# A change to a kernel

A Trainium2 kernel in Tile for eight cores. Each change is traced through the code before it is run; then its result is given, and at the end why.

## The inputs

From the reference program:

~~~python
D_MODEL = 2048
BATCH = 1
SEQ = 1024
DEPTH = 2
CHUNK = 64
D_MIX = D_MODEL
POOL_WINDOWS = (2, 4, 8, 16)
A_WIDTH = D_MIX // 4
A_GROUP = A_WIDTH // len(POOL_WINDOWS)
B_WIDTH = D_MIX // 2
B_HEAD_DIM = 64
B_HEADS = B_WIDTH // B_HEAD_DIM
B_KV_HEADS = 2
B_WINDOW = 128
B_WINDOW_CHUNKS = B_WINDOW // CHUNK
ROPE_THETA = 500000.0
ROPE_DIM = B_HEAD_DIM // 4
C_WIDTH = D_MIX - A_WIDTH - B_WIDTH
C_HEAD_DIM = 64
C_HEADS = C_WIDTH // C_HEAD_DIM
C_LEFT_CHUNKS = 8
C_BAND_CHUNKS = C_LEFT_CHUNKS + 1
C_MAX_REL = 128
SPLIT_SIZES = (A_WIDTH, A_WIDTH,
               B_WIDTH, B_KV_HEADS * B_HEAD_DIM, B_KV_HEADS * B_HEAD_DIM, B_WIDTH,
               C_WIDTH, C_WIDTH, C_WIDTH, C_WIDTH)
D_IN = sum(SPLIT_SIZES)
VALUE_SLOTS = (0, 4, 8)
DEEPNORM_ALPHA = (2.0 * DEPTH) ** 0.25
DEEPNORM_BETA = (8.0 * DEPTH) ** -0.25
LN_EPS = 1e-5
NEG_INF = -1e30
kernel_name = "hybrid_pool_swa_chunkrel_deepnorm"
_drawn_inputs = setup_float32
def setup_float32(seed: int = 0) -> dict:
    key = jax.random.key(0)
    ks = jax.random.split(key, 9)
    x = jax.random.normal(ks[0], (BATCH, SEQ, D_MODEL), jnp.float32)
    col_scale = []
    for i, s in enumerate(SPLIT_SIZES):
        col_scale.append(np.full((s,), DEEPNORM_BETA if i in VALUE_SLOTS else 1.0, np.float32))
    col_scale = jnp.asarray(np.concatenate(col_scale))
    w_in = jax.random.normal(ks[1], (DEPTH, D_MODEL, D_IN), jnp.float32) * (D_MODEL ** -0.5) * col_scale
    a_group_w = jax.random.normal(ks[2], (DEPTH, len(POOL_WINDOWS), A_GROUP, A_GROUP), jnp.float32) * (A_GROUP ** -0.5)
    a_scale = 1.0 + 0.1 * jax.random.normal(ks[3], (DEPTH, A_WIDTH), jnp.float32)
    b_sinks = 0.5 * jax.random.normal(ks[4], (DEPTH, B_HEADS), jnp.float32)
    c_rel_bias = 0.5 * jax.random.normal(ks[5], (DEPTH, C_HEADS, 2 * C_MAX_REL + 1), jnp.float32)
    w_out = jax.random.normal(ks[6], (DEPTH, D_MIX, D_MODEL), jnp.float32) * (D_MIX ** -0.5) * DEEPNORM_BETA
    ln_gain = 1.0 + 0.05 * jax.random.normal(ks[7], (DEPTH, D_MODEL), jnp.float32)
    ln_bias = 0.02 * jax.random.normal(ks[8], (DEPTH, D_MODEL), jnp.float32)
    return {"x": x, "w_in": w_in, "a_group_w": a_group_w, "a_scale": a_scale,
            "b_sinks": b_sinks, "c_rel_bias": c_rel_bias, "w_out": w_out,
            "ln_gain": ln_gain, "ln_bias": ln_bias}
def setup_float32(seed=0):
    import zlib
    import numpy as np
    out = dict(_drawn_inputs(seed))
    spreads = {}
    factors = {'a_scale': 8.0, 'b_sinks': 8.0, 'c_rel_bias': 8.0}
    for name, (base, spread) in spreads.items():
        noise = np.random.default_rng([zlib.crc32(name.encode()), seed]).standard_normal(out[name].shape)
        drawn = base * np.exp(spread * noise) if base else spread * noise
        out[name] = __import__('jax').numpy.asarray(drawn.astype(out[name].dtype))
    for name, factor in factors.items():
        out[name] = (out[name] * factor).astype(out[name].dtype)
    return out
def setup_inputs():
    return {k: jnp.asarray(v).astype(jnp.bfloat16) for k, v in setup_float32(0).items()}
~~~

## The kernel

This version passes the check below.

~~~python
import math
import ml_dtypes
import numpy as np
import concourse.bass as bass
import concourse.tile as tile
from concourse import mybir
BF = mybir.dt.bfloat16
F32 = mybir.dt.float32
ALU = mybir.AluOpType
AF = mybir.ActivationFunctionType
AX = mybir.AxisListType
GROUPS = [list(range(8))]
ALPHA = (2.0 * 2) ** 0.25
EPS = 1e-5
NEG = -1e30
def input_shard_spec():
    every = ("core_a", "core_b", "hbm")
    return {
        "a_group_w": (None, ("core_a", "core_b"), None, "hbm"),
        "a_scale": (None, every),
        "b_sinks": (None, every),
        "c_rel_bias": (None, every, None),
    }
def _bf(a):
    return np.ascontiguousarray(a.astype(ml_dtypes.bfloat16))
def _consts():
    ident = np.eye(128, dtype=np.float32)
    anti = ident[::-1]
    rot = np.zeros((128, 128), np.float32)
    for h in (0, 64):
        for d in range(8):
            rot[h + d + 8, h + d] = -1.0
            rot[h + d, h + d + 8] = 1.0
    inv = 500000.0 ** (-np.arange(8, dtype=np.float64) / 8)
    ang = np.arange(1024, dtype=np.float64)[None, :] * inv[:, None]
    cos = np.ones((128, 1024))
    sin = np.zeros((128, 1024))
    for h in (0, 64):
        for o in (0, 8):
            cos[h + o : h + o + 8] = np.cos(ang)
            sin[h + o : h + o + 8] = np.sin(ang)
    mats = np.concatenate([ident, anti, rot], axis=1)
    trig = np.concatenate([cos, sin], axis=1)
    bands = np.zeros((8, 128, 384), np.float32)
    for core in range(8):
        w = (2, 4, 8, 16)[core // 2]
        for t in range(128):
            for s in range(max(0, t - w + 1), t + 1):
                bands[core, s, t] += 1.0 / w
                bands[core, s, 256 + t] += 1.0 / min(t + 1, w)
            for s in range(t - w + 1, 0):
                bands[core, 128 + s, 128 + t] += 1.0 / w
            bands[core, t, t] -= 1.0
            bands[core, t, 256 + t] -= 1.0
    return _bf(mats), _bf(trig), _bf(bands)
def kernel(tc: tile.TileContext, ins: dict, outs: list) -> None:
    nc = tc.nc
    x, w_in, w_out = ins["x"], ins["w_in"], ins["w_out"]
    out = outs[0]
    pid = nc.partition_id()
    mats_np, trig_np, bands_np = _consts()
    mats_d = nc.inline_tensor(mats_np, name="mats_c")
    trig_d = nc.inline_tensor(trig_np, name="trig_c")
    bands_d = nc.inline_tensor(bands_np, name="bands_c")
    from contextlib import ExitStack
    es = ExitStack()
    with es:
        cst = es.enter_context(tc.sbuf_pool(name="cst", bufs=1))
        big = es.enter_context(tc.sbuf_pool(name="big", bufs=1))
        att = es.enter_context(tc.sbuf_pool(name="att", bufs=2))
        sml = es.enter_context(tc.sbuf_pool(name="sml", bufs=4))
        ps = es.enter_context(tc.psum_pool(name="ps", bufs=2))
        dram = es.enter_context(tc.tile_pool(name="dram", bufs=1, space=bass.MemoryType.DRAM))
        mats = cst.tile([128, 384], BF, name="mats")
        nc.sync.dma_start(out=mats[:], in_=mats_d[:, :])
        ident, anti, rot = mats[:, 0:128], mats[:, 128:256], mats[:, 256:384]
        bands = cst.tile([128, 384], BF, name="bands")
        nc.scalar.dma_start(out=bands[:], in_=bands_d[bass.ds(pid, 1), :, :].rearrange("o p c -> p (o c)"))
        GW = []
        for l in range(2):
            gw = cst.tile([128, 64], BF, name=f"gw{l}")
            nc.scalar.dma_start(out=gw[:], in_=ins["a_group_w"][l, 0, :, :])
            asc = cst.tile([128, 64], BF, name=f"asc{l}")
            nc.scalar.dma_start(out=asc[:], in_=ins["a_scale"][l, :].partition_broadcast(128))
            GW.append((gw, asc))
        gbr = cst.tile([64, 128], BF, name="gbr")
        for l in range(2):
            for i, n in enumerate(("ln_gain", "ln_bias")):
                nc.scalar.dma_start(
                    out=gbr[l * 32 + i * 16 : l * 32 + i * 16 + 16, :],
                    in_=ins[n][l, :].rearrange("(j p) -> j p", p=128),
                )
        sink = cst.tile([128, 2], BF, name="sink")
        relc = cst.tile([128, 4], BF, name="relc")
        for l in range(2):
            for h in range(2):
                nc.scalar.dma_start(
                    out=sink[h * 64 : (h + 1) * 64, l : l + 1],
                    in_=ins["b_sinks"][l, h : h + 1].partition_broadcast(64),
                )
            nc.scalar.dma_start(out=relc[:, 2 * l : 2 * l + 1], in_=ins["c_rel_bias"][l, 0, 129:257].rearrange("(p o) -> p o", o=1))
            nc.scalar.dma_start(out=relc[:, 2 * l + 1 : 2 * l + 2], in_=ins["c_rel_bias"][l, 0, 1:129].rearrange("(p o) -> p o", o=1))
        xr = []
        for rb in range(4):
            t = big.tile([128, 2048], BF, name=f"xr{rb}", tag=("wo6_0", "wo6_1", "wo7_0", "wo7_1")[rb])
            nc.sync.dma_start(out=t[:], in_=x[0, rb * 128 : (rb + 1) * 128, :])
            xr.append(t)
        def load_w(l, order=("cqk", "av", "cv", "gac", "bq", "bkv", "gb"), res=None):
            segs = {
                "cqk": [(3328 + pid * 64, 64, 0), (3840 + pid * 64, 64, 64)],
                "cv": [(4352 + pid * 64, 64, 0)],
                "bq": [(1024 + pid * 128, 128, 0)],
                "bkv": [(2048 + (pid // 4) * 64, 64, 0), (2176 + (pid // 4) * 64, 64, 64)],
                "gac": [(4864 + pid * 64, 64, 0), (512 + pid * 64, 64, 64)],
                "gb": [(2304 + pid * 128, 128, 0)],
                "av": [((pid // 2) * 128, 128, 0)],
            }
            res = {} if res is None else res
            for n in order:
                t = big.tile([128, 16, 128], BF, name="w_" + n)
                for off, width, dst in segs[n]:
                    nc.sync.dma_start(
                        out=t[:, :, dst : dst + width],
                        in_=w_in[l, :, bass.ds(off, width)].rearrange("(k p) c -> p k c", p=128),
                    )
                res[n] = t
            return res
        W0 = load_w(0, order=("cqk",))
        xown_r = big.tile([128, 2048], BF, name="xown_r", tag="wo5_1")
        for h in range(2):
            nc.sync.dma_start(
                out=xown_r[h * 64 : (h + 1) * 64, :], in_=x[0, bass.ds(pid * 64 + 512 * h, 64), :]
            )
        load_w(0, ("av", "cv", "gac"), W0)
        trig = cst.tile([128, 2048], BF, name="trig")
        nc.sync.dma_start(out=trig[:], in_=trig_d[:, :])
        load_w(0, ("bq", "bkv", "gb"), W0)
        def load_wout(l):
            res = []
            for r in range(8):
                t = big.tile([128, 2048], BF, name=f"wo{r}_0", tag=f"wo{r}_0")
                nc.sync.dma_start(out=t[:], in_=w_out[l, 512 + r * 128 : 640 + r * 128, :])
                u = big.tile([128, 2048], BF, name=f"wo{r}_1", tag=f"wo{r}_1")
                nc.sync.dma_start(out=u[0:64, :], in_=w_out[l, 1536 + r * 64 : 1600 + r * 64, :])
                nc.sync.dma_start(out=u[64:128, :], in_=w_out[l, r * 64 : 64 + r * 64, :])
                res.append((t, u))
            return res
        WO = load_wout(0)
        ones = cst.tile([128, 128], BF, name="ones")
        nc.vector.memset(ones[:], 1.0 / 2048)
        qB = [cst.tile([128, 8, 2, 64], BF, name=f"qB{i}") for i in range(2)]
        qC = [cst.tile([128, 512], BF, name=f"qC{i}") for i in range(2)]
        kB = cst.tile([128, 64 + 1024], BF, name="kB")
        kvb = cst.tile([128, 64 + 1024], BF, name="kvb")
        kC = cst.tile([128, 1024], BF, name="kC")
        vB = [cst.tile([128, 8, 192], BF, name=f"vB{i}") for i in range(2)]
        vC = cst.tile([128, 8, 192], BF, name="vC")
        for i in range(2):
            nc.gpsimd.memset(qB[i][64:128, :, :, :], 0.0)
            nc.gpsimd.memset(qC[i][64:128, :], 0.0)
            nc.gpsimd.memset(vB[i][:], 0.0)
        nc.gpsimd.memset(kB[64:128, :], 0.0)
        nc.gpsimd.memset(kB[0:64, 0:64], 0.0)
        nc.gpsimd.memset(kvb[:, 0:64], 0.0)
        nc.gpsimd.memset(kC[64:128, :], 0.0)
        nc.gpsimd.memset(vC[:, :, 64:128], 0.0)
        flip = [0]
        def evac(o, i):
            flip[0] ^= 1
            if flip[0]:
                nc.vector.tensor_copy(o, i)
            else:
                nc.scalar.copy(o, i)
        xT = [big.tile([128, 8, 16, 64], BF, name=f"xT{h}") for h in range(2)]
        for rb in range(4):
            for k0 in (0, 8):
                tp = ps.tile([128, 8, 128], BF, name="tp", tag="tp")
                for k in range(8):
                    nc.tensor.transpose(tp[:, k, :], xr[rb][:, (k0 + k) * 128 : (k0 + k + 1) * 128], ident)
                evac(
                    xT[0][:, 2 * rb : 2 * rb + 2, k0 : k0 + 8, :].rearrange("p r k t -> p k r t"),
                    tp[:].rearrange("p k (r t) -> p k r t", r=2),
                )
        def gather(dst, src):
            with tc.collective(replica_groups=GROUPS, shared_outs=[dst], sems=1) as cc:
                (recv,) = cc.sems
                inc = cc.remote_dma_broadcast_einops(dst, src, remote_sem=recv, repeat="R p f -> S p R f")
                cc.wait_inc(recv, inc, acquire=[dst])
        def alltoall(dst, src):
            with tc.collective(replica_groups=GROUPS, shared_outs=[dst], sems=1) as cc:
                (recv,) = cc.sems
                inc = cc.remote_dma_broadcast_einops(dst, src, remote_sem=recv, rearrange="R p S f -> S p R f")
                cc.wait_inc(recv, inc, acquire=[dst])
        def own_x():
            xown = [att.tile([128, 16, 64], BF, name=f"xown{h}") for h in range(2)]
            for k0 in (0, 8):
                tp = ps.tile([128, 8, 128], BF, name="tp", tag="tp")
                for k in range(8):
                    nc.tensor.transpose(tp[:, k, :], xown_r[:, (k0 + k) * 128 : (k0 + k + 1) * 128], ident)
                for h in (1, 0):
                    evac(xown[h][:, k0 : k0 + 8, :], tp[:, :, h * 64 : (h + 1) * 64])
            gather(xT[1][:].rearrange("p r k t -> p r (k t)"), xown[1][:].rearrange("p k t -> p (k t)"))
            return xown
        gbT = cst.tile([128, 64], BF, name="gbT")
        def prep_ln():
            tp = ps.tile([128, 64], BF, name="tpg", tag="tp")
            nc.tensor.transpose(tp[:], gbr[:], ident[0:64, 0:64])
            nc.vector.tensor_copy(gbT[:], tp[:])
        def prep_fold(l, W):
            gws = cst.tile([128, 64], BF, name=f"gws{l}")
            nc.vector.tensor_mul(gws[:], GW[l][0][:], GW[l][1][:])
            avT = att.tile([128, 16, 128], BF, name="avT", tag="z", bufs=1)
            for k0 in (0, 8):
                tp = ps.tile([128, 8, 128], BF, name="tp", tag="tp")
                for k in range(8):
                    nc.tensor.transpose(tp[:, k, :], W["av"][:, k0 + k, :], ident)
                evac(avT[:, k0 : k0 + 8, :], tp[:])
            for k0 in (0, 8):
                tp = ps.tile([128, 8, 64], F32, name="tpf", tag="tp")
                for k in range(8):
                    nc.tensor.matmul(tp[:, k, :], lhsT=avT[:, k0 + k, :], rhs=gws[:], start=True, stop=True)
                evac(W["cv"][:, k0 : k0 + 8, 64:128], tp[:])
        def prep_bias():
            ext = att.tile([1, 2, 768], BF, name="ext", tag="th", bufs=1)
            tp = ps.tile([1, 512], F32, name="tpb", tag="tp")
            for i in range(4):
                nc.tensor.matmul(tp[:, i * 128 : (i + 1) * 128], lhsT=relc[:, i : i + 1], rhs=anti, start=True, stop=True)
            nc.vector.tensor_copy(ext[:, :, 511:767], tp[:].rearrange("p (l u) -> p l u", l=2))
            nc.vector.tensor_copy(ext[:, :, 0:511], ext[:, :, 511:512].to_broadcast([1, 2, 511]))
            dext = dram.tile([1, 2, 768], BF, name="dext")
            nc.scalar.dma_start(out=dext[:, :, 0:767], in_=ext[:, :, 0:767])
            return dext
        def prep_bias2(dext):
            res = []
            for l in range(2):
                g = att.tile([128, 640], BF, name="gtoep", tag="P", bufs=3)
                src = dext[:, l, :]
                src = bass.AP(src.tensor, src.offset, [[1, 128], [1, 640]])
                nc.scalar.dma_start(out=g[:], in_=src)
                biasC = cst.tile([128, 640], BF, name=f"biasC{l}")
                for a, b in ((0, 512), (512, 640)):
                    tb = ps.tile([128, 512], F32, name="tpb2", tag="tp")
                    nc.tensor.matmul(tb[:, 0 : b - a], lhsT=anti, rhs=g[:, a:b], start=True, stop=True)
                    nc.vector.tensor_scalar(biasC[:, a:b], tb[:, 0 : b - a], 8.0, None, op0=ALU.mult)
                nc.gpsimd.memset(biasC[64:128, 0:64], NEG)
                nc.gpsimd.memset(biasC[0:64, 576:640], NEG)
                sk = cst.tile([128, 2], F32, name=f"sk{l}")
                nc.vector.tensor_copy(sk[:, 0:1], sink[:, l : l + 1])
                nc.vector.tensor_scalar(sk[:, 1:2], sink[:, l : l + 1], 8.0, None, op0=ALU.mult)
                res.append((biasC, sk))
            return res
        last = {}
        def inproj_tile(w, h):
            p = ps.tile([128, 512], F32, name="mm", tag="mm")
            for k in range(16):
                last["mm"] = nc.tensor.matmul(p[:], lhsT=w[:, k, :], rhs=xT[h][:, :, k, :], start=(k == 0), stop=(k == 15))
            return p
        def gate(w, h, name):
            p = inproj_tile(w, h)
            th = att.tile([128, 512], F32, name="th", tag="th", bufs=1)
            nc.scalar.activation(th[:], p[:], AF.Tanh, scale=0.5)
            g = att.tile([128, 512], BF, name=name)
            nc.vector.scalar_tensor_tensor(g[:], th[:], 1.0, p[:], op0=ALU.add, op1=ALU.mult)
            return g
        def in_cqk(W, h):
            sl = slice(h * 512, (h + 1) * 512)
            p = inproj_tile(W["cqk"], h)
            nc.scalar.copy(qC[h][0:64, :], p[0:64, :])
            nc.vector.tensor_copy(kC[0:64, sl], p[64:128, :])
        def in_cv(W, h):
            p = inproj_tile(W["cv"], h)
            vt = att.tile([128, 512], BF, name="vt", tag="vt")
            nc.scalar.copy(vt[:], p[:])
            tp = ps.tile([128, 4, 128], BF, name="tpv", tag="tp")
            for b in range(4):
                nc.tensor.transpose(tp[:, b, :], vt[:, b * 128 : (b + 1) * 128], ident)
            nc.vector.tensor_copy(vC[:, 4 * h : 4 * h + 4, 0:64], tp[:, :, 0:64])
            nc.vector.tensor_copy(vC[:, 4 * h : 4 * h + 4, 128:192], tp[:, :, 64:128])
        def in_bkv(W, h):
            cos, sin = trig[:, h * 512 : (h + 1) * 512], trig[:, 1024 + h * 512 : 1024 + (h + 1) * 512]
            p = inproj_tile(W["bkv"], h)
            ksl = slice(64 + h * 512, 64 + (h + 1) * 512)
            nc.scalar.copy(kvb[:, ksl], p[:])
            pr = ps.tile([128, 512], F32, name="tpr", tag="tp")
            nc.tensor.matmul(pr[:], lhsT=rot, rhs=kvb[:, ksl], start=True, stop=True)
            t1 = att.tile([64, 512], BF, name="t1k", tag="t1")
            nc.vector.tensor_mul(t1[:], pr[0:64, :], sin[0:64, :])
            t2 = att.tile([64, 512], BF, name="t2k", tag="t2")
            nc.vector.tensor_mul(t2[:], kvb[0:64, ksl], cos[0:64, :])
            nc.vector.tensor_add(kB[0:64, ksl], t1[:], t2[:])
            tp = ps.tile([128, 8, 128], BF, name="tp", tag="tp")
            for c in range(8):
                c0 = (8 * h + c) * 64
                nc.tensor.transpose(tp[:, c, :], kvb[:, c0 : c0 + 128], ident)
            nc.vector.tensor_copy(vB[h][:, :, 64:128], tp[:, :, 64:128])
        def in_bq(W, h):
            cos, sin = trig[:, h * 512 : (h + 1) * 512], trig[:, 1024 + h * 512 : 1024 + (h + 1) * 512]
            p = inproj_tile(W["bq"], h)
            qb = att.tile([128, 512], BF, name="qb", tag="vt")
            nc.scalar.copy(qb[:], p[:])
            pr = ps.tile([128, 512], F32, name="tpr", tag="tp")
            nc.tensor.matmul(pr[:], lhsT=rot, rhs=qb[:], start=True, stop=True)
            t1 = att.tile([128, 512], BF, name="t1q", tag="t1")
            nc.vector.tensor_mul(t1[:], pr[:], sin)
            t2 = att.tile([128, 512], BF, name="t2q", tag="t2")
            nc.vector.tensor_mul(t2[:], qb[:], cos)
            for hh in range(2):
                hs = slice(hh * 64, hh * 64 + 64)
                nc.vector.tensor_add(
                    qB[h][0:64, :, hh, :],
                    t1[hs, :].rearrange("p (c t) -> p c t", t=64),
                    t2[hs, :].rearrange("p (c t) -> p c t", t=64),
                )
        def inproj(W, h):
            in_cqk(W, h)
            in_cv(W, h)
            gac = gate(W["gac"], h, "gac")
            in_bq(W, h)
            in_bkv(W, h)
            gb = gate(W["gb"], h, "gb")
            return gac, gb
        def c_unit(h, b, biasC, gac, mixs):
            gb_ = 4 * h + b
            nk = min(5, gb_ + 1)
            n = nk * 128
            k0 = (gb_ + 1 - nk) * 128
            sc = ps.tile([128, 1024], F32, name="sc", tag="sc")
            q = qC[h][:, b * 128 : (b + 1) * 128]
            for a in range(0, n, 512):
                e = min(n, a + 512)
                nc.tensor.matmul(sc[:, a:e], lhsT=q, rhs=kC[:, k0 + a : k0 + e], start=True, stop=True)
            s = sc
            m = sml.tile([128, 1], F32, name="m")
            nc.vector.tensor_tensor_reduce(
                s[:, 0:n], sc[:, 0:n], biasC[:, 640 - n : 640], 1.0, -3.0e38, ALU.add, ALU.max, m[:]
            )
            nm = sml.tile([128, 1], F32, name="nm")
            nc.vector.tensor_scalar(nm[:], m[:], -0.125, None, op0=ALU.mult)
            P = att.tile([128, 640], BF, name="P", tag="P", bufs=3)
            lsum = sml.tile([128, 1], F32, name="lsum")
            nc.scalar.activation(P[:, 0:n], s[:, 0:n], AF.Exp, bias=nm[:], scale=0.125, accum_out=lsum[:])
            r = sml.tile([128, 1], F32, name="r")
            nc.vector.reciprocal(r[:], lsum[:])
            dg = att.tile([128, 128], BF, name="dg")
            nc.vector.tensor_scalar(dg[:], ident, r[:], None, op0=ALU.mult)
            pT = att.tile([128, 640], BF, name="pT", tag="pT", bufs=3)
            for a in range(0, nk, 4):
                e = min(nk, a + 4)
                tp = ps.tile([128, 512], F32, name="tpp", tag="tp")
                for j in range(a, e):
                    nc.tensor.matmul(tp[:, (j - a) * 128 : (j - a + 1) * 128], lhsT=P[:, j * 128 : (j + 1) * 128], rhs=dg[:], start=True, stop=True)
                evac(pT[:, a * 128 : e * 128], tp[:, 0 : (e - a) * 128])
            o = sc[:, 640:768]
            for j in range(nk):
                nc.tensor.matmul(o, lhsT=vC[:, gb_ + 1 - nk + j, 0:128], rhs=pT[:, j * 128 : (j + 1) * 128], start=(j == 0), stop=False)
            if gb_ == 0:
                nc.tensor.matmul(o, lhsT=vC[:, 0, 64:192], rhs=bands[:, 256:384], start=False, stop=True)
            else:
                nc.tensor.matmul(o, lhsT=vC[:, gb_, 64:192], rhs=bands[:, 0:128], start=False, stop=False)
                nc.tensor.matmul(o, lhsT=vC[:, gb_ - 1, 64:192], rhs=bands[:, 128:256], start=False, stop=True)
            nc.vector.scalar_tensor_tensor(
                mixs[:, 2 * b : 2 * b + 2, 1, :],
                o.rearrange("p (s t) -> p s t", t=64),
                0.5,
                gac[:, b * 128 : (b + 1) * 128].rearrange("p (s t) -> p s t", t=64),
                op0=ALU.mult,
                op1=ALU.mult,
            )
        def b_unit(h, g, sk, gb, mixs):
            sc = ps.tile([128, 1024], F32, name="sc", tag="sc")
            for i in range(4):
                c = 4 * g + i
                c0 = (8 * h + c) * 64
                nc.tensor.matmul(sc[:, i * 128 : (i + 1) * 128], lhsT=qB[h][:, c, :, :], rhs=kB[:, c0 : c0 + 128], start=True, stop=True)
            first = h == 0 and g == 0
            m = sml.tile([128, 4], F32, name="mb")
            if first:
                nc.vector.reduce_max(m[:, 0:1], sc[:, 64:128], axis=AX.X)
                nc.vector.reduce_max(m[:, 1:4], sc[:, 128:512].rearrange("p (c k) -> p c k", k=128), axis=AX.X)
            else:
                nc.vector.reduce_max(m[:], sc[:, 0:512].rearrange("p (c k) -> p c k", k=128), axis=AX.X)
            nm = sml.tile([128, 4], F32, name="nmb")
            nc.vector.tensor_scalar(nm[:], m[:], sk[:, 1:2], -0.125, op0=ALU.max, op1=ALU.mult)
            P = att.tile([128, 512], BF, name="Pb", tag="P", bufs=3)
            lsum = sml.tile([128, 4], F32, name="lsb")
            for i in range(4):
                lo = i * 128 + (64 if first and i == 0 else 0)
                hi = (i + 1) * 128
                if first and i == 0:
                    nc.gpsimd.memset(P[:, 0:64], 0.0)
                nc.scalar.activation(P[:, lo:hi], sc[:, lo:hi], AF.Exp, bias=nm[:, i : i + 1], scale=0.125, accum_out=lsum[:, i : i + 1])
            esk = sml.tile([128, 4], F32, name="esk")
            nc.scalar.activation(esk[:], nm[:], AF.Exp, bias=sk[:, 0:1])
            nc.vector.tensor_add(lsum[:], lsum[:], esk[:])
            r = sml.tile([128, 4], F32, name="rb")
            nc.vector.reciprocal(r[:], lsum[:])
            dg = att.tile([128, 4, 128], BF, name="dgb")
            tp = ps.tile([128, 512], F32, name="tpp", tag="tp")
            for i in range(4):
                nc.vector.tensor_scalar(dg[:, i, :], ident, r[:, i : i + 1], None, op0=ALU.mult)
                nc.tensor.matmul(tp[:, i * 128 : (i + 1) * 128], lhsT=P[:, i * 128 : (i + 1) * 128], rhs=dg[:, i, :], start=True, stop=True)
            pT = att.tile([128, 512], BF, name="pTb", tag="pT", bufs=3)
            evac(pT[:], tp[:])
            for i in range(4):
                c = 4 * g + i
                o = sc[:, 512 + i * 64 : 576 + i * 64]
                nc.tensor.matmul(o, lhsT=vB[h][:, c, 64:192], rhs=pT[:, i * 128 : i * 128 + 64], start=True, stop=False)
                nc.tensor.matmul(o, lhsT=vB[h][:, c, 0:128], rhs=pT[:, i * 128 + 64 : i * 128 + 128], start=False, stop=True)
            nc.vector.scalar_tensor_tensor(
                mixs[:, 4 * g : 4 * g + 4, 0, :],
                sc[:, 512:768].rearrange("p (s t) -> p s t", t=64),
                0.5,
                gb[:, g * 256 : (g + 1) * 256].rearrange("p (s t) -> p s t", t=64),
                op0=ALU.mult,
                op1=ALU.mult,
            )
        def attention(h, biasC, sk, gac, gb):
            mixs = att.tile([128, 8, 2, 64], BF, name="mixs")
            mixg = att.tile([128, 8, 2, 64], BF, name="mixg")
            for b in range(4):
                c_unit(h, b, biasC, gac, mixs)
                if b % 2 == 1:
                    b_unit(h, b // 2, sk, gb, mixs)
            alltoall(mixg[:].rearrange("p r a t -> p r (a t)"), mixs[:].rearrange("p r a t -> p r (a t)"))
            return mixg
        def outproj(l, h, mixg, xo, WO):
            z = att.tile([128, 16, 64], F32, name="z", tag="z", bufs=1)
            zz = att.tile([128, 16, 2, 64], BF, name="zz", bufs=1)
            for j0 in (0, 8):
                p = ps.tile([128, 8, 64], F32, name="mm", tag="mm")
                for j in range(8):
                    n = 0
                    for r in range(8):
                        for a in range(2):
                            nc.tensor.matmul(
                                p[:, j, :],
                                lhsT=WO[r][a][:, (j0 + j) * 128 : (j0 + j + 1) * 128],
                                rhs=mixg[:, r, a, :],
                                start=(n == 0),
                                stop=(n == 15),
                            )
                            n += 1
                js = slice(j0, j0 + 8)
                nc.vector.scalar_tensor_tensor(z[:, js, :], xo[:, js, :], ALPHA, p[:], op0=ALU.mult, op1=ALU.add)
                nc.scalar.copy(zz[:, js, 0, :], z[:, js, :])
                nc.scalar.activation(zz[:, js, 1, :], z[:, js, :], AF.Square)
            st = ps.tile([128, 128], F32, name="tps", tag="tp")
            for j in range(16):
                nc.tensor.matmul(st[:], lhsT=ones[:], rhs=zz[:, j, :, :], start=(j == 0), stop=(j == 15))
            mu = sml.tile([128, 128], F32, name="mu", bufs=2)
            nc.vector.tensor_copy(mu[:], st[:])
            var = sml.tile([128, 64], F32, name="var", bufs=2)
            nc.vector.tensor_mul(var[:], mu[:, 0:64], mu[:, 0:64])
            nc.vector.tensor_sub(var[:], mu[:, 64:128], var[:])
            nc.vector.tensor_scalar(var[:], var[:], 0.0, EPS, op0=ALU.max, op1=ALU.add)
            rstd = sml.tile([128, 64], BF, name="rstd", bufs=2)
            nc.scalar.activation(var[:], var[:], AF.Ln)
            nc.scalar.activation(rstd[:], var[:], AF.Exp, scale=-0.5)
            zc = att.tile([128, 16, 64], BF, name="zc", tag="zc", bufs=1)
            full = [128, 16, 64]
            nc.vector.tensor_sub(zc[:], z[:], mu[:, 0:64].unsqueeze(1).to_broadcast(full))
            nc.vector.tensor_mul(zc[:], zc[:], rstd[:].unsqueeze(1).to_broadcast(full))
            nc.vector.tensor_mul(zc[:], zc[:], gbT[:, l * 32 : l * 32 + 16].unsqueeze(2).to_broadcast(full))
            xo2 = att.tile([128, 16, 64], BF, name=f"xown{h}")
            nc.vector.tensor_add(xo2[:], zc[:], gbT[:, l * 32 + 16 : l * 32 + 32].unsqueeze(2).to_broadcast(full))
            return xo2
        def finish(h, xo):
            of = att.tile([128, 1024], BF, name="of", tag="zc", bufs=1)
            tp = ps.tile([128, 8, 128], BF, name="tp", tag="tp")
            for j in range(16):
                half = slice((j // 8) * 64, (j // 8) * 64 + 64)
                nc.tensor.transpose(tp[half, j % 8, :], xo[:, j, :], ident)
            evac(of[:], tp[:].rearrange("p k c -> p (k c)"))
            og = xT[h][:].rearrange("p r k t -> p r (k t)")
            gather(og, of[:])
            for j2 in range(2):
                nc.sync.dma_start(
                    out=out[0, h * 512 : (h + 1) * 512, j2 * 1024 : (j2 + 1) * 1024].rearrange("(r t) c -> t r c", t=64),
                    in_=og[j2 * 64 : (j2 + 1) * 64, :, :],
                )
        W = W0
        prep_ln()
        dext = prep_bias()
        for l in range(2):
            if l == 0:
                in_cqk(W, 0)
                with tc.issue_after(last["mm"].ins):
                    xown = own_x()
                    prep_fold(0, W)
                in_cv(W, 0)
                with tc.issue_after(last["mm"].ins):
                    bias = prep_bias2(dext)
                gac = gate(W["gac"], 0, "gac")
                in_bq(W, 0)
                in_bkv(W, 0)
                gates = gac, gate(W["gb"], 0, "gb")
            else:
                gates = inproj(W, 0)
            biasC, sk = bias[l]
            mix0 = attention(0, biasC, sk, *gates)
            gates = inproj(W, 1)
            if l == 0:
                W = load_w(1)
            mix1 = attention(1, biasC, sk, *gates)
            if l == 0:
                prep_fold(1, W)
            xo0 = outproj(l, 0, mix0, xown[0], WO)
            if l == 0:
                gather(xT[0][:].rearrange("p r k t -> p r (k t)"), xo0[:].rearrange("p k t -> p (k t)"))
            xo1 = outproj(l, 1, mix1, xown[1], WO)
            if l == 0:
                gather(xT[1][:].rearrange("p r k t -> p r (k t)"), xo1[:].rearrange("p k t -> p (k t)"))
                WO = load_wout(1)
            else:
                finish(0, xo0)
                finish(1, xo1)
            xown = [xo0, xo1]
~~~

## The check

Each version is built for the chip and then run in the instruction-level simulator with its race detector on. The run must end, and the outputs must be finite and agree with the reference within bounds. A version can fail by a data race, a semaphore race, a deadlock, NaN or inf, wrong values, a read of memory that it has not written, or a refusal by the build. The simulator fills memory that was never written with NaN and refuses most reads of bytes that still belong to an earlier tile. Tile gives a tile its slot at its first write; tiles of one tag take their slots in the order in which the code first writes them, while other ready work may be reordered; a deadlock over slots is found when the kernel is built.

## Change 1, to the kernel above

~~~diff
--- before.py
+++ after.py
@@ -83,6 +83,10 @@
             asc = cst.tile([128, 64], BF, name=f"asc{l}")
             nc.scalar.dma_start(out=asc[:], in_=ins["a_scale"][l, :].partition_broadcast(128))
             GW.append((gw, asc))
+        trigo = cst.tile([128, 2, 2, 64], BF, name="trigo")
+        for i in range(2):
+            for h in range(2):
+                nc.scalar.dma_start(out=trigo[:, i, h, :], in_=trig_d[:, bass.ds(pid * 64 + (i * 1024 + h * 512), 64)])
         gbr = cst.tile([64, 128], BF, name="gbr")
         for l in range(2):
             for i, n in enumerate(("ln_gain", "ln_bias")):
@@ -100,22 +104,31 @@
                 )
             nc.scalar.dma_start(out=relc[:, 2 * l : 2 * l + 1], in_=ins["c_rel_bias"][l, 0, 129:257].rearrange("(p o) -> p o", o=1))
             nc.scalar.dma_start(out=relc[:, 2 * l + 1 : 2 * l + 2], in_=ins["c_rel_bias"][l, 0, 1:129].rearrange("(p o) -> p o", o=1))
+        xown_r = big.tile([128, 2048], BF, name="xown_r", tag="wo5_1")
+        for h in range(2):
+            nc.sync.dma_start(
+                out=xown_r[h * 64 : (h + 1) * 64, :], in_=x[0, bass.ds(pid * 64 + 512 * h, 64), :]
+            )
         xr = []
         for rb in range(4):
             t = big.tile([128, 2048], BF, name=f"xr{rb}", tag=("wo6_0", "wo6_1", "wo7_0", "wo7_1")[rb])
             nc.sync.dma_start(out=t[:], in_=x[0, rb * 128 : (rb + 1) * 128, :])
             xr.append(t)
-        def load_w(l, order=("cqk", "av", "cv", "gac", "bq", "bkv", "gb"), res=None):
+        def load_w(l, order=("cqk", "bq", "gb", "av", "cv", "gac"), res=None):
             segs = {
                 "cqk": [(3328 + pid * 64, 64, 0), (3840 + pid * 64, 64, 64)],
                 "cv": [(4352 + pid * 64, 64, 0)],
                 "bq": [(1024 + pid * 128, 128, 0)],
-                "bkv": [(2048 + (pid // 4) * 64, 64, 0), (2176 + (pid // 4) * 64, 64, 64)],
                 "gac": [(4864 + pid * 64, 64, 0), (512 + pid * 64, 64, 64)],
                 "gb": [(2304 + pid * 128, 128, 0)],
                 "av": [((pid // 2) * 128, 128, 0)],
             }
             res = {} if res is None else res
+            if "bkv" in order:
+                t = big.tile([128, 16, 256], BF, name="w_bkv")
+                nc.sync.dma_start(out=t[:], in_=w_in[l, :, 2048:2304].rearrange("(k p) c -> p k c", p=128))
+                res["bkv"] = t
+                order = tuple(n for n in order if n != "bkv")
             for n in order:
                 t = big.tile([128, 16, 128], BF, name="w_" + n)
                 for off, width, dst in segs[n]:
@@ -125,16 +138,11 @@
                     )
                 res[n] = t
             return res
-        W0 = load_w(0, order=("cqk",))
-        xown_r = big.tile([128, 2048], BF, name="xown_r", tag="wo5_1")
-        for h in range(2):
-            nc.sync.dma_start(
-                out=xown_r[h * 64 : (h + 1) * 64, :], in_=x[0, bass.ds(pid * 64 + 512 * h, 64), :]
-            )
-        load_w(0, ("av", "cv", "gac"), W0)
+        W0 = load_w(0, order=("cqk", "bkv"))
+        load_w(0, ("bq",), W0)
         trig = cst.tile([128, 2048], BF, name="trig")
         nc.sync.dma_start(out=trig[:], in_=trig_d[:, :])
-        load_w(0, ("bq", "bkv", "gb"), W0)
+        load_w(0, ("gb", "av", "cv", "gac"), W0)
         def load_wout(l):
             res = []
             for r in range(8):
@@ -150,8 +158,7 @@
         nc.vector.memset(ones[:], 1.0 / 2048)
         qB = [cst.tile([128, 8, 2, 64], BF, name=f"qB{i}") for i in range(2)]
         qC = [cst.tile([128, 512], BF, name=f"qC{i}") for i in range(2)]
-        kB = cst.tile([128, 64 + 1024], BF, name="kB")
-        kvb = cst.tile([128, 64 + 1024], BF, name="kvb")
+        kvb = [cst.tile([128, 64 + 1024], BF, name=f"kvb{i}") for i in range(2)]
         kC = cst.tile([128, 1024], BF, name="kC")
         vB = [cst.tile([128, 8, 192], BF, name=f"vB{i}") for i in range(2)]
         vC = cst.tile([128, 8, 192], BF, name="vC")
@@ -159,9 +166,8 @@
             nc.gpsimd.memset(qB[i][64:128, :, :, :], 0.0)
             nc.gpsimd.memset(qC[i][64:128, :], 0.0)
             nc.gpsimd.memset(vB[i][:], 0.0)
-        nc.gpsimd.memset(kB[64:128, :], 0.0)
-        nc.gpsimd.memset(kB[0:64, 0:64], 0.0)
-        nc.gpsimd.memset(kvb[:, 0:64], 0.0)
+        for i in range(2):
+            nc.gpsimd.memset(kvb[i][:, 0:64], 0.0)
         nc.gpsimd.memset(kC[64:128, :], 0.0)
         nc.gpsimd.memset(vC[:, :, 64:128], 0.0)
         flip = [0]
@@ -276,22 +282,34 @@
                 nc.tensor.transpose(tp[:, b, :], vt[:, b * 128 : (b + 1) * 128], ident)
             nc.vector.tensor_copy(vC[:, 4 * h : 4 * h + 4, 0:64], tp[:, :, 0:64])
             nc.vector.tensor_copy(vC[:, 4 * h : 4 * h + 4, 128:192], tp[:, :, 64:128])
-        def in_bkv(W, h):
-            cos, sin = trig[:, h * 512 : (h + 1) * 512], trig[:, 1024 + h * 512 : 1024 + (h + 1) * 512]
-            p = inproj_tile(W["bkv"], h)
-            ksl = slice(64 + h * 512, 64 + (h + 1) * 512)
-            nc.scalar.copy(kvb[:, ksl], p[:])
-            pr = ps.tile([128, 512], F32, name="tpr", tag="tp")
-            nc.tensor.matmul(pr[:], lhsT=rot, rhs=kvb[:, ksl], start=True, stop=True)
-            t1 = att.tile([64, 512], BF, name="t1k", tag="t1")
-            nc.vector.tensor_mul(t1[:], pr[0:64, :], sin[0:64, :])
-            t2 = att.tile([64, 512], BF, name="t2k", tag="t2")
-            nc.vector.tensor_mul(t2[:], kvb[0:64, ksl], cos[0:64, :])
-            nc.vector.tensor_add(kB[0:64, ksl], t1[:], t2[:])
+        def kv_own(l, h, W, xo):
+            p = ps.tile([128, 2, 64], F32, name="tpk", tag="tp")
+            for a in range(2):
+                for k in range(16):
+                    nc.tensor.matmul(p[:, a, :], lhsT=W["bkv"][:, k, a * 128 : (a + 1) * 128], rhs=xo[:, k, :], start=(k == 0), stop=(k == 15))
+            raw = sml.tile([128, 64], BF, name="kvraw", bufs=2)
+            nc.scalar.copy(raw[:], p[:, 0, :])
+            kvs = att.tile([128, 2, 4, 64], BF, name="kvs", bufs=1)
+            for e in range(2):
+                es_ = slice(e * 64, e * 64 + 64)
+                nc.vector.tensor_copy(kvs[64:128, e], p[es_, 1, :].unsqueeze(1).to_broadcast([64, 4, 64]))
+            pr = ps.tile([128, 64], F32, name="tpkr", tag="tp")
+            nc.tensor.matmul(pr[:], lhsT=rot, rhs=raw[:], start=True, stop=True)
+            t1 = sml.tile([128, 64], BF, name="kt1", bufs=2)
+            t2 = sml.tile([128, 64], BF, name="kt2", bufs=2)
+            nc.vector.tensor_mul(t1[:], pr[:], trigo[:, 1, h, :])
+            nc.vector.tensor_mul(t2[:], raw[:], trigo[:, 0, h, :])
+            nc.vector.tensor_add(t1[:], t1[:], t2[:])
+            for e in range(2):
+                es_ = slice(e * 64, e * 64 + 64)
+                nc.vector.tensor_copy(kvs[0:64, e], t1[es_, :].unsqueeze(1).to_broadcast([64, 4, 64]))
+            dst = kvb[l][:, 64 + h * 512 : 64 + (h + 1) * 512].rearrange("p (r t) -> p r t", t=64)
+            alltoall(dst, kvs[:].rearrange("p e s t -> p (e s) t"))
+        def v_rows(l, h):
             tp = ps.tile([128, 8, 128], BF, name="tp", tag="tp")
             for c in range(8):
                 c0 = (8 * h + c) * 64
-                nc.tensor.transpose(tp[:, c, :], kvb[:, c0 : c0 + 128], ident)
+                nc.tensor.transpose(tp[:, c, :], kvb[l][:, c0 : c0 + 128], ident)
             nc.vector.tensor_copy(vB[h][:, :, 64:128], tp[:, :, 64:128])
         def in_bq(W, h):
             cos, sin = trig[:, h * 512 : (h + 1) * 512], trig[:, 1024 + h * 512 : 1024 + (h + 1) * 512]
@@ -300,9 +318,9 @@
             nc.scalar.copy(qb[:], p[:])
             pr = ps.tile([128, 512], F32, name="tpr", tag="tp")
             nc.tensor.matmul(pr[:], lhsT=rot, rhs=qb[:], start=True, stop=True)
-            t1 = att.tile([128, 512], BF, name="t1q", tag="t1")
+            t1 = att.tile([128, 512], BF, name="t1q", tag="t1", bufs=1)
             nc.vector.tensor_mul(t1[:], pr[:], sin)
-            t2 = att.tile([128, 512], BF, name="t2q", tag="t2")
+            t2 = att.tile([128, 512], BF, name="t2q", tag="t2", bufs=1)
             nc.vector.tensor_mul(t2[:], qb[:], cos)
             for hh in range(2):
                 hs = slice(hh * 64, hh * 64 + 64)
@@ -311,13 +329,13 @@
                     t1[hs, :].rearrange("p (c t) -> p c t", t=64),
                     t2[hs, :].rearrange("p (c t) -> p c t", t=64),
                 )
-        def inproj(W, h):
+        def inproj(l, W, h):
             in_cqk(W, h)
+            in_bq(W, h)
+            gb = gate(W["gb"], h, "gb")
             in_cv(W, h)
             gac = gate(W["gac"], h, "gac")
-            in_bq(W, h)
-            in_bkv(W, h)
-            gb = gate(W["gb"], h, "gb")
+            v_rows(l, h)
             return gac, gb
         def c_unit(h, b, biasC, gac, mixs):
             gb_ = 4 * h + b
@@ -366,12 +384,12 @@
                 op0=ALU.mult,
                 op1=ALU.mult,
             )
-        def b_unit(h, g, sk, gb, mixs):
+        def b_unit(l, h, g, sk, gb, mixs):
             sc = ps.tile([128, 1024], F32, name="sc", tag="sc")
             for i in range(4):
                 c = 4 * g + i
                 c0 = (8 * h + c) * 64
-                nc.tensor.matmul(sc[:, i * 128 : (i + 1) * 128], lhsT=qB[h][:, c, :, :], rhs=kB[:, c0 : c0 + 128], start=True, stop=True)
+                nc.tensor.matmul(sc[:, i * 128 : (i + 1) * 128], lhsT=qB[h][:, c, :, :], rhs=kvb[l][:, c0 : c0 + 128], start=True, stop=True)
             first = h == 0 and g == 0
             m = sml.tile([128, 4], F32, name="mb")
             if first:
@@ -414,16 +432,16 @@
                 op0=ALU.mult,
                 op1=ALU.mult,
             )
-        def attention(h, biasC, sk, gac, gb):
+        def attention(l, h, biasC, sk, gac, gb):
             mixs = att.tile([128, 8, 2, 64], BF, name="mixs")
             mixg = att.tile([128, 8, 2, 64], BF, name="mixg")
             for b in range(4):
                 c_unit(h, b, biasC, gac, mixs)
                 if b % 2 == 1:
-                    b_unit(h, b // 2, sk, gb, mixs)
+                    b_unit(l, h, b // 2, sk, gb, mixs)
             alltoall(mixg[:].rearrange("p r a t -> p r (a t)"), mixs[:].rearrange("p r a t -> p r (a t)"))
             return mixg
-        def outproj(l, h, mixg, xo, WO):
+        def outproj(l, h, mixg, xo, WO, mid=None):
             z = att.tile([128, 16, 64], F32, name="z", tag="z", bufs=1)
             zz = att.tile([128, 16, 2, 64], BF, name="zz", bufs=1)
             for j0 in (0, 8):
@@ -432,7 +450,7 @@
                     n = 0
                     for r in range(8):
                         for a in range(2):
-                            nc.tensor.matmul(
+                            last["o"] = nc.tensor.matmul(
                                 p[:, j, :],
                                 lhsT=WO[r][a][:, (j0 + j) * 128 : (j0 + j + 1) * 128],
                                 rhs=mixg[:, r, a, :],
@@ -444,6 +462,9 @@
                 nc.vector.scalar_tensor_tensor(z[:, js, :], xo[:, js, :], ALPHA, p[:], op0=ALU.mult, op1=ALU.add)
                 nc.scalar.copy(zz[:, js, 0, :], z[:, js, :])
                 nc.scalar.activation(zz[:, js, 1, :], z[:, js, :], AF.Square)
+                if mid is not None and j0 == 0:
+                    with tc.issue_after(last["o"].ins):
+                        mid()
             st = ps.tile([128, 128], F32, name="tps", tag="tp")
             for j in range(16):
                 nc.tensor.matmul(st[:], lhsT=ones[:], rhs=zz[:, j, :, :], start=(j == 0), stop=(j == 15))
@@ -478,40 +499,40 @@
                     out=out[0, h * 512 : (h + 1) * 512, j2 * 1024 : (j2 + 1) * 1024].rearrange("(r t) c -> t r c", t=64),
                     in_=og[j2 * 64 : (j2 + 1) * 64, :, :],
                 )
+        def xg(h, xo):
+            gather(xT[h][:].rearrange("p r k t -> p r (k t)"), xo[:].rearrange("p k t -> p (k t)"))
         W = W0
+        xown = own_x()
         prep_ln()
         dext = prep_bias()
-        for l in range(2):
-            if l == 0:
-                in_cqk(W, 0)
-                with tc.issue_after(last["mm"].ins):
-                    xown = own_x()
-                    prep_fold(0, W)
-                in_cv(W, 0)
-                with tc.issue_after(last["mm"].ins):
-                    bias = prep_bias2(dext)
-                gac = gate(W["gac"], 0, "gac")
-                in_bq(W, 0)
-                in_bkv(W, 0)
-                gates = gac, gate(W["gb"], 0, "gb")
-            else:
-                gates = inproj(W, 0)
-            biasC, sk = bias[l]
-            mix0 = attention(0, biasC, sk, *gates)
-            gates = inproj(W, 1)
-            if l == 0:
-                W = load_w(1)
-            mix1 = attention(1, biasC, sk, *gates)
-            if l == 0:
-                prep_fold(1, W)
-            xo0 = outproj(l, 0, mix0, xown[0], WO)
-            if l == 0:
-                gather(xT[0][:].rearrange("p r k t -> p r (k t)"), xo0[:].rearrange("p k t -> p (k t)"))
-            xo1 = outproj(l, 1, mix1, xown[1], WO)
-            if l == 0:
-                gather(xT[1][:].rearrange("p r k t -> p r (k t)"), xo1[:].rearrange("p k t -> p (k t)"))
-                WO = load_wout(1)
-            else:
-                finish(0, xo0)
-                finish(1, xo1)
-            xown = [xo0, xo1]
+        in_cqk(W, 0)
+        with tc.issue_after(last["mm"].ins):
+            for h in range(2):
+                kv_own(0, h, W, xown[h])
+        in_bq(W, 0)
+        gb = gate(W["gb"], 0, "gb")
+        with tc.issue_after(last["mm"].ins):
+            prep_fold(0, W)
+            bias = prep_bias2(dext)
+        in_cv(W, 0)
+        gac = gate(W["gac"], 0, "gac")
+        v_rows(0, 0)
+        mix0 = attention(0, 0, *bias[0], gac, gb)
+        xo0 = outproj(0, 0, mix0, xown[0], WO)
+        xg(0, xo0)
+        g1 = inproj(0, W, 1)
+        W = load_w(1, ("cqk", "bkv", "bq", "gb", "av", "cv", "gac"))
+        kv_own(1, 0, W, xo0)
+        mix1 = attention(0, 1, *bias[0], *g1)
+        xo1 = outproj(0, 1, mix1, xown[1], WO)
+        prep_fold(1, W)
+        xg(1, xo1)
+        kv_own(1, 1, W, xo1)
+        WO = load_wout(1)
+        g0 = inproj(1, W, 0)
+        mix0 = attention(1, 0, *bias[1], *g0)
+        g1 = inproj(1, W, 1)
+        mix1 = attention(1, 1, *bias[1], *g1)
+        xf0 = outproj(1, 0, mix0, xo0, WO)
+        xf1 = outproj(1, 1, mix1, xo1, WO, lambda: finish(0, xf0))
+        finish(1, xf1)
~~~

### Trace

1. Hunks in order.
 - `trigo` [128,2,2,64] BF is added in `cst`, with four loads on the scalar queue.
 - `xown_r` (tag `wo5_1`) is loaded before `xr`.
 - `load_w` makes `w_bkv` [128,16,256], holding all K and V columns 2048:2304. The load order changes.
 - `kB` goes; `kvb` becomes two tiles, one per layer, with columns 0:64 zeroed.
 - `in_bkv` becomes `kv_own` (new tiles `tpk`, `kvraw`, `kvs`, `tpkr`, `kt1`, `kt2`, and an `alltoall`) plus `v_rows`.
 - Tags `t1` and `t2` drop to `bufs=1`.
 - `b_unit` takes keys from `kvb[l]`. `outproj` gains `mid`.
 - The main loop is unrolled, with layer 0 half 0 projected out before half 1 is projected in.

2. Is `trigo` indexed correctly? `trig_d[:, bass.ds(pid * 64 + (i * 1024 + h * 512), 64)]` gives cos at i=0 and sin at i=1. For pid 7, h 1, i 1 the start is 448+1536=1984 and the end 2048, the last column. `kv_own` uses `trigo[:, 1, h, :]` with the rotated value and `trigo[:, 0, h, :]` with the raw one, as the old code used sin and cos. This agrees.

3. Does the exchange route the right head? Weight column block a=0 is K (2048:2176), a=1 is V (2176:2304). Partitions 0:64 of each are KV head 0, 64:128 head 1. `kvs[0:64, e]` holds K of head e and `kvs[64:128, e]` holds V of head e, four copies each. The view `p (e s) t` has destination index 4e+s, so core 5 gets e=1. The old code chose `pid // 4`, also 1. In `dst`, r is the sender, and sender r owns tokens 64r+512h. Columns 64+512h+64r match the old `ksl` layout.

4. Do V rows in `kvb` partitions 64:128 spoil the scores, where `kB` held zeros? The stationary operand is `qB[h][:, c, :, :]`, and `nc.gpsimd.memset(qB[i][64:128, :, :, :], 0.0)` keeps those rows zero while `in_bq` writes only 0:64. Finite V times zero adds nothing. Chunk 0 reads the padding `kvb[i][:, 0:64]`, which is memset. V transposes still land in columns 64:128 of `tp`, as before.

5. Is `tpk` safe in PSUM? Two 16-matmul groups share a bank, at columns 0:64 and 64:128. The a=0 group ends at k=15 before a=1 starts; the Trainium skill's PSUM page says a first matmul clears status bits, not data, so the finished sum stays. `tpk` is 512 bytes within tag `tp`. Copies from `p[es_, 1, :]` read one PSUM input with partition start 0 or 64; `tensor_mul(t1, pr, trigo)` has one PSUM input. Legal.

6. Could early gathers overwrite `xT[0]` in use? A core's `xg(0, xo0)` follows its `mix0` `alltoall`, which needs every sender's `mixs`; each sender's `mixs` needs its gates, its Q and C's K and V from `xT[0]`. All layer 0 reads of `xT[0]` therefore precede the arrival. Each `kvb[l]` half is written once. `mixg` has two slots; the third arrival needs layer 1 inputs, gathered after every core's `outproj(0, 0, ...)`. This holds.

7. Does a slot cycle arise? Tag `xown0` holds the initial tile, `xo0`, then `xf0`; the first is last read in layer 0's `outproj`, so the third write finds a slot. `of` shares `zc` with one slot: `finish(0, xf0)` runs in the second `outproj` before its `zc` is written, and its transposes read `xf0`, which is written earlier. `kvs` with one slot is freed when its send ends. No cycle appears. The closure in `mid` is called after `xf0` is assigned.

8. Does SBUF still fit? Changes per partition: `trigo` +512; `w_bkv` from 4096 to 8192, +4096; `t1` and `t2` −1024 each; `kvs` 2·4·64·2 = +1024; `kvraw`, `kt1`, `kt2` at two slots of 128 each, +768; `kB` replaced by a second `kvb`, 0. Net +4352, so the total must be formed.

9. `big` after: sixteen `wo` tags at 4096 = 65536; six `w_` tags at 4096 = 24576; `w_bkv` 8192; two `xT` at 16384 = 32768. Sum 131072.

10. `att` after: `xown0`, `xown1` 8192; `z` 4096; `th` 3072 (from `ext`); `P` 3840; `gac` and `gb` 4096; `vt` 2048; `t1` and `t2` 2048; `pT` 3840; `dg` 512; `dgb` 2048; `mixs` and `mixg` 8192; `zz` 4096; `zc` 2048; `kvs` 1024. Sum 49152.

11. `cst` after: `mats` and `bands` 1536; `gw`/`asc` 512; `gbr` 256; `sink`, `relc` padded 64; `trig` 4096; `trigo` 512; `ones` 256; `qB` 4096; `qC` 2048; `kvb` 4352; `kC` 2048; `vB` 6144; `vC` 3072; `gbT` 128; `gws` 256; `biasC` 2560; `sk` padded 64. Sum 32000.

12. `sml` after, small tiles padded to 32 bytes: nine tags of four slots, 1152; `mu` 1024; `var` 512; `rstd` 256; new tiles 768. Sum 3712. Total 131072+49152+32000+3712 = 215936 bytes.

13. The Trainium skill's SBUF page gives trn2 224 KiB active less 16 KiB descriptor scratch, about 208 KiB = 212992 bytes. The earlier version totals 215936−4352 = 211584, which fits by 1408 and agrees with its passing. The new total exceeds the limit by 2944 bytes. All four pools enter one `ExitStack` and live together, so no pool's space is reused by another.

14. Weighing: routing, rotation, PSUM groups and slot order all close. The space sum does not: the doubled `w_bkv` outweighs the 2048 bytes given back by `t1` and `t2`. Placement happens at build, before any run, on every schedule. The doubt left is whether the usable size is exactly 208 KiB. The forecast is a refusal for lack of SBUF space.

Verdict before the run: the build refuses it (chance of passing: 36 in 100).

### Result

The version was refused by the build.

~~~text
ValueError: Not enough space for pool "sml" with 3.625 kb per partition, max_allocated=0 in MemoryType.SB. There was 0.59375 kb per partition left
Pool allocated at kernel.py:84
~~~

## Trying a fix

Step 13 found this fault. The message's 3.625 kb for `sml` is step 12's 3712 bytes; 0.59375 kb is 608, so 3104 are missing, against its 2944. A repair must free 3104 bytes while keeping the wide `w_bkv`; tiles whose lives do not overlap can share slots.

~~~diff
--- before.py
+++ after.py
@@ -228,5 +228,5 @@
                 evac(W["cv"][:, k0 : k0 + 8, 64:128], tp[:])
         def prep_bias():
-            ext = att.tile([1, 2, 768], BF, name="ext", tag="th", bufs=1)
+            ext = att.tile([1, 2, 768], BF, name="ext", tag="z", bufs=1)
             tp = ps.tile([1, 512], F32, name="tpb", tag="tp")
             for i in range(4):
@@ -288,5 +288,5 @@
                 for k in range(16):
                     nc.tensor.matmul(p[:, a, :], lhsT=W["bkv"][:, k, a * 128 : (a + 1) * 128], rhs=xo[:, k, :], start=(k == 0), stop=(k == 15))
-            raw = sml.tile([128, 64], BF, name="kvraw", bufs=2)
+            raw = sml.tile([128, 64], BF, name="kvraw", bufs=1)
             nc.scalar.copy(raw[:], p[:, 0, :])
             kvs = att.tile([128, 2, 4, 64], BF, name="kvs", bufs=1)
@@ -296,6 +296,6 @@
             pr = ps.tile([128, 64], F32, name="tpkr", tag="tp")
             nc.tensor.matmul(pr[:], lhsT=rot, rhs=raw[:], start=True, stop=True)
-            t1 = sml.tile([128, 64], BF, name="kt1", bufs=2)
-            t2 = sml.tile([128, 64], BF, name="kt2", bufs=2)
+            t1 = sml.tile([128, 64], BF, name="kt1", bufs=1)
+            t2 = sml.tile([128, 64], BF, name="kt2", bufs=1)
             nc.vector.tensor_mul(t1[:], pr[:], trigo[:, 1, h, :])
             nc.vector.tensor_mul(t2[:], raw[:], trigo[:, 0, h, :])
@@ -478,5 +478,5 @@
             nc.scalar.activation(var[:], var[:], AF.Ln)
             nc.scalar.activation(rstd[:], var[:], AF.Exp, scale=-0.5)
-            zc = att.tile([128, 16, 64], BF, name="zc", tag="zc", bufs=1)
+            zc = att.tile([128, 16, 64], BF, name="zc", tag="zz", bufs=1)
             full = [128, 16, 64]
             nc.vector.tensor_sub(zc[:], z[:], mu[:, 0:64].unsqueeze(1).to_broadcast(full))
@@ -487,5 +487,5 @@
             return xo2
         def finish(h, xo):
-            of = att.tile([128, 1024], BF, name="of", tag="zc", bufs=1)
+            of = att.tile([128, 1024], BF, name="of", tag="th", bufs=1)
             tp = ps.tile([128, 8, 128], BF, name="tp", tag="tp")
             for j in range(16):
~~~

`zc` in `zz` frees 2048 bytes, `ext` in `z` 1024, and single slots for `kvraw`, `kt1` and `kt2` 384: 3456 against 3104. `zc` follows the last read of `zz` through `mu`; `of` takes `th` after every gate; `ext` is stored before `avT` needs its slot. No slot cycle is seen. The main doubt is a fault in the new collectives or order that the refusal hid. Chance of passing: 71 in 100.

The patched version passed the check.

The run confirms that the patch cures the refusal and reveals no second fault; the patched version was not run on a chip. Its 3456 bytes leave 352 spare. It keeps the change's exchange and wide load. It gives up some overlap: the next `zz` waits for the last read of `zc`, `avT` for the store of `ext`, and `kvraw`, `kt1` and `kt2` lose their second slots. No run tested one edit alone.

## Why change 1 failed

SBUF pools open together in one `ExitStack` must fit one partition together, whatever the order of the work. The limit follows from the builder's message and the trace's sums: `cst`, `big` and `att`, placed before `sml`, take 212224 bytes, and the message gives 608 left, 212832 in all. Before the change these lines were protected only by room: the earlier kernel totals 211584, 1248 under that limit, and the change adds 4352 net.

The build refuses the version, so no program exists.

The trace in hindsight. Steps 8 to 13 decided it. Recounted, the pool sums of steps 9 to 12 are right.

Step 13 is false in its limit and margins: "208 KiB = 212992 bytes", "fits by 1408" and "exceeds the limit by 2944 bytes". The limit is 212832, so the earlier kernel had 1248 spare and the new one is 3104 over. The skill page says about 208 KiB; the missing 160 bytes are not explained by the printed lines.

The doubt in step 14 over the usable size is settled by the message. The trace named no second fault, and the patched version passed with the routing and exchange of steps 2 to 6 kept, save for the slot counts of `kvraw`, `kt1` and `kt2`.

To carry over. When a change widens a weight tile and adds exchange buffers in a kernel whose pools are all open at once, add up every pool in bytes before and after. Treat the skill page's roughly 208 KiB as an upper figure, since here the builder offered 160 bytes less.
